# Attention scores: how the query-tile scores are placed in PSUM and scheduled on the tensor engine

A Trainium2 kernel in raw Bass, reviewed for correctness before it was run.

## The reference

~~~python
import jax, jax.numpy as jnp
from jax import lax
import numpy as np
D_MODEL = 1024
BATCH = 1
SEQ = 512
DEPTH = 1
HEAD_DIM = 64
MOBA_HEADS = 8
MOBA_BLOCK = 256
MOBA_TOPK = 3
SWA_Q_HEADS = 8
SWA_KV_HEADS = 2
SWA_WINDOW = 128
N_REL_BUCKETS = 32
REL_MAX_DISTANCE = 2048
D_FF = 4 * D_MODEL
Q_CHUNK = 128
NORM_EPS = 1e-6
MOBA_WIDTH = MOBA_HEADS * HEAD_DIM
SWA_Q_WIDTH = SWA_Q_HEADS * HEAD_DIM
SWA_KV_WIDTH = SWA_KV_HEADS * HEAD_DIM
N_ATTN_HEADS = MOBA_HEADS + SWA_Q_HEADS
IN_WIDTH = 3 * MOBA_WIDTH + SWA_Q_WIDTH + 2 * SWA_KV_WIDTH + 2 * D_MODEL
kernel_name = "hybrid_moba_swa_gated_block"
def rms_norm(x, g):
    xf = x.astype(jnp.float32)
    y = xf * lax.rsqrt(jnp.mean(xf * xf, axis=-1, keepdims=True) + NORM_EPS)
    return (y * g.astype(jnp.float32)).astype(x.dtype)
def rel_bucket(dist):
    n = jnp.maximum(dist, 0)
    exact = N_REL_BUCKETS // 2
    nf = jnp.maximum(n, 1).astype(jnp.float32)
    large = exact + (jnp.log(nf / exact) / np.float32(np.log(REL_MAX_DISTANCE / exact))
                     * (N_REL_BUCKETS - exact)).astype(jnp.int32)
    large = jnp.minimum(large, N_REL_BUCKETS - 1)
    return jnp.where(n < exact, n, large)
def moba_attention(q, k, v, bias_table):
    B, H, S, hd = q.shape
    nb = -(-S // MOBA_BLOCK)
    pad = nb * MOBA_BLOCK - S
    kp = jnp.pad(k, ((0, 0), (0, 0), (0, pad), (0, 0)))
    vp = jnp.pad(v, ((0, 0), (0, 0), (0, pad), (0, 0)))
    kb = kp.reshape(B, H, nb, MOBA_BLOCK, hd)
    vb = vp.reshape(B, H, nb, MOBA_BLOCK, hd)
    kmean = jnp.mean(kb.astype(jnp.float32), axis=3)
    gate = jnp.einsum('bhsd,bhnd->bhsn', q.astype(jnp.float32), kmean)
    qblk = jnp.arange(S) // MOBA_BLOCK
    past = jnp.arange(nb)[None, :] < qblk[:, None]
    gate = jnp.where(past[None, None], gate, -jnp.inf)
    n_sel = min(MOBA_TOPK, nb)
    _, sel = lax.top_k(gate, n_sel)
    sel_valid = sel < qblk[None, None, :, None]
    scale = HEAD_DIM ** -0.5
    n_chunks = S // Q_CHUNK
    q_c = q.reshape(B, H, n_chunks, Q_CHUNK, hd).transpose(2, 0, 1, 3, 4)
    sel_c = sel.reshape(B, H, n_chunks, Q_CHUNK, n_sel).transpose(2, 0, 1, 3, 4)
    val_c = sel_valid.reshape(B, H, n_chunks, Q_CHUNK, n_sel).transpose(2, 0, 1, 3, 4)
    b_ix = jnp.arange(B)[:, None, None, None]
    h_ix = jnp.arange(H)[None, :, None, None]
    h5 = jnp.arange(H)[None, :, None, None, None]
    offs = jnp.arange(MOBA_BLOCK)
    bias_t = bias_table.T.astype(jnp.float32)
    n_past = n_sel * MOBA_BLOCK
    def chunk(args):
        c, qc, sc, vc = args
        qpos = c * Q_CHUNK + jnp.arange(Q_CHUNK)
        kg = kb[b_ix, h_ix, sc]
        vg = vb[b_ix, h_ix, sc]
        lp = jnp.einsum('bhqd,bhqnkd->bhqnk', qc, kg).astype(jnp.float32) * scale
        kpos_p = sc[..., None] * MOBA_BLOCK + offs
        lp = lp + bias_t[h5, rel_bucket(qpos[None, None, :, None, None] - kpos_p)]
        lp = jnp.where(vc[..., None], lp, -jnp.inf)
        ob = (c * Q_CHUNK) // MOBA_BLOCK
        ko = lax.dynamic_index_in_dim(kb, ob, axis=2, keepdims=False)
        vo = lax.dynamic_index_in_dim(vb, ob, axis=2, keepdims=False)
        lo = jnp.einsum('bhqd,bhkd->bhqk', qc, ko).astype(jnp.float32) * scale
        d_o = qpos[:, None] - (ob * MOBA_BLOCK + offs)[None, :]
        lo = lo + bias_t[:, rel_bucket(d_o)][None]
        lo = jnp.where((d_o >= 0)[None, None], lo, -jnp.inf)
        logits = jnp.concatenate([lp.reshape(B, H, Q_CHUNK, n_past), lo], axis=-1)
        p = jax.nn.softmax(logits, axis=-1)
        out = (jnp.einsum('bhqk,bhqkd->bhqd', p[..., :n_past].astype(vg.dtype),
                          vg.reshape(B, H, Q_CHUNK, n_past, hd))
               + jnp.einsum('bhqk,bhkd->bhqd', p[..., n_past:].astype(vo.dtype), vo))
        return out.astype(q.dtype)
    outs = lax.map(chunk, (jnp.arange(n_chunks), q_c, sel_c, val_c))
    return outs.transpose(1, 2, 0, 3, 4).reshape(B, H, S, hd)
def swa_attention(q, k, v, sinks, bias_table):
    B, HQ, S, hd = q.shape
    HKV = k.shape[1]
    G = HQ // HKV
    W = SWA_WINDOW
    nb = S // W
    qb = q.reshape(B, HKV, G, nb, W, hd)
    kb = k.reshape(B, HKV, nb, W, hd)
    vb = v.reshape(B, HKV, nb, W, hd)
    zpad = ((0, 0), (0, 0), (1, 0), (0, 0), (0, 0))
    kband = jnp.concatenate([jnp.pad(kb, zpad)[:, :, :-1], kb], axis=3)
    vband = jnp.concatenate([jnp.pad(vb, zpad)[:, :, :-1], vb], axis=3)
    scale = HEAD_DIM ** -0.5
    logits = jnp.einsum('bkgnqd,bkncd->bkgnqc', qb, kband).astype(jnp.float32) * scale
    kj = jnp.arange(2 * W) - W
    dist = jnp.arange(W)[:, None] - kj[None, :]
    bias = bias_table.T.astype(jnp.float32)[:, rel_bucket(dist)].reshape(HKV, G, 1, W, 2 * W)
    in_win = (dist >= 0) & (dist < W)
    real = (jnp.arange(nb)[:, None] * W + kj[None, :]) >= 0
    mask = in_win[None] & real[:, None, :]
    logits = jnp.where(mask, logits + bias, -jnp.inf)
    sink = jnp.broadcast_to(sinks.astype(jnp.float32).reshape(1, HKV, G, 1, 1, 1),
                            logits.shape[:-1] + (1,))
    p = jax.nn.softmax(jnp.concatenate([logits, sink], axis=-1), axis=-1)[..., :-1]
    out = jnp.einsum('bkgnqc,bkncd->bkgnqd', p.astype(vband.dtype), vband)
    return out.reshape(B, HQ, S, hd).astype(q.dtype)
def _heads(t, n):
    B, S, _ = t.shape
    return t.reshape(B, S, n, HEAD_DIM).transpose(0, 2, 1, 3)
def _merge_heads(t):
    B, H, S, hd = t.shape
    return t.transpose(0, 2, 1, 3).reshape(B, S, H * hd)
def setup_inputs(seed: int = 0) -> dict:
    key = jax.random.key(seed)
    ks = jax.random.split(key, 20)
    f32 = jnp.float32
    nrm = lambda k, shape, s: jax.random.normal(k, shape, f32) * s
    return {
        "x": nrm(ks[0], (BATCH, SEQ, D_MODEL), 1.0),
        "rel_bias": nrm(ks[1], (N_REL_BUCKETS, N_ATTN_HEADS), 0.5),
        "g_mix": 1.0 + nrm(ks[2], (DEPTH, D_MODEL), 0.02),
        "w_in": nrm(ks[3], (DEPTH, D_MODEL, IN_WIDTH), D_MODEL ** -0.5),
        "b_gate": nrm(ks[4], (DEPTH, 2 * D_MODEL), 0.02),
        "q_norm_a": 1.0 + nrm(ks[5], (DEPTH, HEAD_DIM), 0.02),
        "k_norm_a": 1.0 + nrm(ks[6], (DEPTH, HEAD_DIM), 0.02),
        "q_norm_b": 1.0 + nrm(ks[7], (DEPTH, HEAD_DIM), 0.02),
        "k_norm_b": 1.0 + nrm(ks[8], (DEPTH, HEAD_DIM), 0.02),
        "sinks": nrm(ks[9], (DEPTH, SWA_Q_HEADS), 0.5),
        "w_branch_a": nrm(ks[10], (DEPTH, MOBA_WIDTH, D_MODEL), MOBA_WIDTH ** -0.5),
        "w_branch_b": nrm(ks[11], (DEPTH, SWA_Q_WIDTH, D_MODEL), SWA_Q_WIDTH ** -0.5),
        "w_out": nrm(ks[12], (DEPTH, D_MODEL, D_MODEL), D_MODEL ** -0.5),
        "g_ffn": 1.0 + nrm(ks[13], (DEPTH, D_MODEL), 0.02),
        "w_ff1": nrm(ks[14], (DEPTH, D_MODEL, D_FF), D_MODEL ** -0.5),
        "w_ff2": nrm(ks[15], (DEPTH, D_FF, D_MODEL), D_FF ** -0.5),
    }
def reference(x, rel_bias, g_mix, w_in, b_gate, q_norm_a, k_norm_a, q_norm_b, k_norm_b,
              sinks, w_branch_a, w_branch_b, w_out, g_ffn, w_ff1, w_ff2):
    bias_a = rel_bias[:, :MOBA_HEADS]
    bias_b = rel_bias[:, MOBA_HEADS:]
    splits = np.cumsum([MOBA_WIDTH, MOBA_WIDTH, MOBA_WIDTH, SWA_Q_WIDTH,
                        SWA_KV_WIDTH, SWA_KV_WIDTH, D_MODEL]).tolist()
    for l in range(DEPTH):
        h = rms_norm(x, g_mix[l])
        proj = h @ w_in[l]
        qa, ka, va, qb, kb, vb, ga, gb = jnp.split(proj, splits, axis=-1)
        qa = rms_norm(_heads(qa, MOBA_HEADS), q_norm_a[l])
        ka = rms_norm(_heads(ka, MOBA_HEADS), k_norm_a[l])
        va = _heads(va, MOBA_HEADS)
        qb = rms_norm(_heads(qb, SWA_Q_HEADS), q_norm_b[l])
        kb = rms_norm(_heads(kb, SWA_KV_HEADS), k_norm_b[l])
        vb = _heads(vb, SWA_KV_HEADS)
        ya = _merge_heads(moba_attention(qa, ka, va, bias_a))
        yb = _merge_heads(swa_attention(qb, kb, vb, sinks[l], bias_b))
        gate_a = jax.nn.sigmoid((ga + b_gate[l, :D_MODEL]).astype(jnp.float32)).astype(x.dtype)
        gate_b = jax.nn.sigmoid((gb + b_gate[l, D_MODEL:]).astype(jnp.float32)).astype(x.dtype)
        merged = gate_a * (ya @ w_branch_a[l]) + gate_b * (yb @ w_branch_b[l])
        x = x + merged @ w_out[l]
        h2 = rms_norm(x, g_ffn[l])
        x = x + jnp.square(jax.nn.relu(h2 @ w_ff1[l])) @ w_ff2[l]
    return x
_drawn_inputs = setup_inputs
def setup_inputs(seed=0):
    import zlib
    import numpy as np
    out = dict(_drawn_inputs(seed))
    spreads = {}
    factors = {'g_mix': 8.0,
     'b_gate': 8.0,
     'q_norm_a': 8.0,
     'k_norm_a': 8.0,
     'q_norm_b': 8.0,
     'k_norm_b': 8.0,
     'sinks': 29.841,
     'g_ffn': 8.669}
    for name, (base, spread) in spreads.items():
        noise = np.random.default_rng([zlib.crc32(name.encode()), seed]).standard_normal(out[name].shape)
        drawn = base * np.exp(spread * noise) if base else spread * noise
        out[name] = __import__('jax').numpy.asarray(drawn.astype(out[name].dtype))
    for name, factor in factors.items():
        out[name] = (out[name] * factor).astype(out[name].dtype)
    return out
~~~

## The kernel before

This version passed the check below.

Parts that the change does not touch are left out, as marked.

~~~python
import numpy as np
import concourse.bass as bass
from concourse import mybir
from contextlib import ExitStack
D, S, HD, DFF = 1024, 512, 64, 4096
P = 128
KT = D // P
QT = S // P
NBUCKET, MAXDIST, WINDOW = 32, 2048, 128
EPS = 1e-6
MASK = -1e30
NH = 16
KV_B, V_B = 0, 5
N_QKV, N_GATE, N_BRANCH, N_OUT = 18, 16, 8, 8
G_GATE = N_QKV
G_BRANCH = G_GATE + N_GATE
G_OUT = G_BRANCH + N_BRANCH
G_FF = G_OUT + N_OUT
CHUNKS = 4
PER_CHUNK = 16
N_SLABS = G_FF + CHUNKS * PER_CHUNK
LATE = G_BRANCH + 2
LOOP_FROM = LATE + 2
RAW, WS = 4, 2
FIRST = 2
N_REST = KT // FIRST - 1
WARM_UP = 10
QKV_KIND = ["k", "q", "q", "q", "q", "v"] + ["k", "q"] * 4 + ["v"] * 4
QKV_TILE = [0, 1, 2, 3, 4, 0] + [5, 9, 6, 10, 7, 11, 8, 12] + [1, 2, 3, 4]
K_SLAB = {t: g for g, t in enumerate(QKV_TILE) if QKV_KIND[g] == "k"}
Y_B, Y_A = 1, 9
C_MIX, C_FFN, C_BGATE, C_NORM, C_SINK, N_PAR = 0, 8, 16, 32, 36, 44
T_A, T_B, N_TAB = 0, 640, 1024
STEPS = 4 * NH // 2
def norm_column(slab):
    return C_NORM + (0 if slab < V_B else 2) + (QKV_KIND[slab] == "q")
def build(nc, x_t, slabs, params, table, onehot, tab_dram, out):
    F32, R = mybir.dt.float32, mybir.dt.float32r
    ALU, ACT = mybir.AluOpType, mybir.ActivationFunctionType
    ctx = ExitStack()
    with ctx:
        def sb(name, shape, dt):
            return ctx.enter_context(nc.sbuf_tensor(name, shape, dt))
        def sem(name):
            return ctx.enter_context(nc.semaphore(name))
        w_raw = sb("w_raw", [P, RAW, D], F32)
        w_hi, w_lo = sb("w_hi", [P, WS, D], R), sb("w_lo", [P, WS, D], R)
        x_hi, x_lo = sb("x_hi", [P, KT, S], R), sb("x_lo", [P, KT, S], R)
        qk_hi, qk_lo = sb("qk_hi", [P, 13, S], R), sb("qk_lo", [P, 13, S], R)
        v_parts = sb("v_parts", [P, 5, QT, 4, HD], R)
        store = sb("store", [P, 16, S], F32)
        pt_hi, pt_lo = sb("pt_hi", [P, QT, S], R), sb("pt_lo", [P, QT, S], R)
        y_both = sb("y_both", [P, S], F32)
        probs = sb("probs", [P, 4, S], F32)
        bias_m = sb("bias_m", [P, 4, S], F32)
        r_all = sb("r_all", [P, S], F32)
        ident = sb("ident", [P, P], F32)
# ... lines 58 to 62 left out
        bank = [ctx.enter_context(nc.psum_tensor(f"bank{i}", [P, 512], F32)) for i in range(8)]
# ... lines 64 to 70 left out
        pre_v = store[:, 10, :]
        tab = bias_m[0:NH, 0:2, :].rearrange("p a n -> p (a n)")
        hot = probs[0:NBUCKET + 1, 0:2, :].rearrange("p a n -> p (a n)")
        tabw = probs[0:NBUCKET + 1, 2, 0:NH]
        tmp_a, tmp_b = probs[:, 0, :], probs[:, 1, :]
        arrived = [sem(f"slab_arrived{i}") for i in range(RAW)]
        x_arrived = [sem(f"x_arrived{i}") for i in range(KT)]
# ... lines 78 to 87 left out
        x_hi_ready, x_lo_ready = sem("x_hi_ready"), sem("x_lo_ready")
        xsq_ready, xsum_ready = sem("xsq_ready"), sem("xsum_ready")
        first_arrived = [sem("first_arrived0"), sem("first_arrived1")]
        first_ready = sem("first_ready")
        rest_ready = sem("rest_ready")
        ms_done, ms_ready, r_root_ready, r_ready = (sem(n) for n in ("ms_done", "ms_ready", "r_root_ready", "r_ready"))
        tab_done, tab_copied = sem("tab_done"), sem("tab_copied")
        pre_ready, pre_v_ready = sem("pre_ready"), sem("pre_v_ready")
        sq_ready, ss_done, ss_read = sem("sq_ready"), sem("ss_done"), sem("ss_read")
        sq_lo_ready = sem("sq_lo_ready")
        root_ready, fix_ready = sem("root_ready"), sem("fix_ready")
        qk_hi_ready, qk_lo_ready = sem("qk_hi_ready"), sem("qk_lo_ready")
        vt_done, v_hi_ready, v_lo_ready = sem("vt_done"), sem("v_hi_ready"), sem("v_lo_ready")
        scores_done, max_ready = sem("scores_done"), sem("max_ready")
        sink_ready, exp_ready = sem("sink_ready"), sem("exp_ready")
        rec_ready, probs_ready = sem("rec_ready"), sem("probs_ready")
        pt_done, pt_hi_ready, pt_lo_ready = sem("pt_done"), sem("pt_hi_ready"), sem("pt_lo_ready")
        pv_done, y_part_ready, y_sum_ready = sem("pv_done"), sem("y_part_ready"), sem("y_sum_ready")
        y_hi_ready, y_lo_ready = sem("y_hi_ready"), sem("y_lo_ready")
        gate_ready = sem("gate_ready")
        part_ready, m_ready = sem("part_ready"), sem("m_ready")
        m_hi_ready, m_lo_ready = sem("m_hi_ready"), sem("m_lo_ready")
        x2_arrived = [sem(f"x2_arrived{i}") for i in range(KT)]
        x1_hi_ready, x1_lo_ready = sem("x1_hi_ready"), sem("x1_lo_ready")
        x1sq_ready, x1sum_ready = sem("x1sq_ready"), sem("x1sum_ready")
        ms2_done, ms2_ready, r2_ready = sem("ms2_done"), sem("ms2_ready"), sem("r2_ready")
        relu_ready, u_hi_ready, u_lo_ready = sem("relu_ready"), sem("u_hi_ready"), sem("u_lo_ready")
        scaled_ready, rest_sum_ready = sem("scaled_ready"), sem("rest_sum_ready")
        out_ready = sem("out_ready")
        half_done = sem("half_done")
        def qk_count(slab):
            return sum(kind != "v" for kind in QKV_KIND[:slab])
        def v_count(slab):
            return sum(kind == "v" for kind in QKV_KIND[:slab])
        def read(g):
            return g - N_QKV + 1
        def acc(g):
            return bank[{3: 5, 4: 6, 5: 7}.get(g, g % 3)]
        N_QK, N_V = qk_count(N_QKV), v_count(N_QKV)
        def key_tiles(i, qt):
            return QT - 1 - qt, min(2, qt + 1) if i < 8 else qt + 1
        HEADS = [slice(0, HD), slice(HD, P)]
        def units(step):
            p, qt = step // QT, QT - 1 - step % QT
            return [(2 * step + e, 2 * p + e, e, qt) for e in range(2)]
        def q_tile(i):
            return (1 + i // 2) if i < 8 else (Y_A + i // 2 - 4)
        def k_tile(i):
            return 0 if i < 8 else 5 + i // 2 - 4
        def y_tile(p):
            return (Y_B + p) if p < 4 else (Y_A + p - 4)
        def branch_banks(n):
            return (bank[3], bank[1]) if n % 2 else (bank[0], bank[4])
        def y_bank(e):
            return bank[2] if e else bank[7]
        def y_part(i):
            return store[0:HD, 14 + i % 2, :] if i < NH - 4 else bias_m[0:HD, i % 2, :]
        HALF_TOKENS = [slice(0, S // 2), slice(S // 2, S)]
        block = ctx.enter_context(nc.Block())
        @block.sync
        def _(sp):
            def load_slab(g):
                if g >= RAW:
                    if g < RAW + 2:
                        sp.wait_ge(first_ready, g - RAW + 1)
                    if g > RAW:
                        sp.wait_ge(w_lo_ready, g - RAW)
                    else:
                        sp.wait_ge(rest_ready, N_REST)
                sp.dma_start(w_raw[:, g % RAW, :], slabs[g]).then_inc(arrived[g % RAW], 16)
            def load_first(g):
                sp.dma_start(w_raw[:, g, 0:FIRST * P], slabs[g][:, 0:FIRST * P]).then_inc(first_arrived[g], 16)
            def load_rest(g):
                sp.dma_start(w_raw[:, g, FIRST * P:D], slabs[g][:, FIRST * P:D]).then_inc(arrived[g], 16)
            def load_bias(i):
                if i >= 4:
                    sp.wait_ge(max_ready, 8 * (i // 2 - 1))
                else:
                    sp.wait_ge(tab_stored, 16)
                at, n = (T_B, 2 * P) if i < 8 else (T_A, S)
                src = bass.AP(tensor=tab_dram.tensor, offset=i * N_TAB + at, ap=[[1, P], [1, n]])
                sp.dma_start(bias_m[:, i % 4, 0:n], src).then_inc(bias_arrived[i % 4], 16)
            sp.dma_start(par[:, :], params).then_inc(par_arrived, 16)
            for k in range(KT):
                sp.dma_start(store[:, k, :], x_t[k]).then_inc(x_arrived[k], 16)
                if k == 0:
                    load_first(0)
                if k == 1:
                    load_rest(0)
            load_first(1)
            load_rest(1)
            sp.dma_start(hot, onehot).then_inc(tab_arrived, 16)
            sp.dma_start(tabw[0:NBUCKET, :], table).then_inc(tab_arrived, 16)
            for g in range(2, G_FF):
# ... lines 182 to 184 left out
                if g == 16:
                    for i in range(4):
                        load_bias(i)
                if g >= G_GATE + 7 and (g - G_GATE - 3) % 2 == 0 and g - G_GATE - 3 < NH:
                    load_bias(g - G_GATE - 3)
                    load_bias(g - G_GATE - 2)
# ... lines 191 to 210 left out
        def _(pool):
# ... lines 212 to 219 left out
            for g in range(2):
                pool.wait_ge(w_hi_ready, 2 * g + 2)
                for k in range(FIRST, KT, FIRST):
                    part = slice(P * k, P * (k + FIRST))
                    pool.tensor_tensor(w_lo[:, g, part], w_raw[:, g, part], w_hi[:, g, part].bitcast(F32),
                                       ALU.subtract).then_inc(w_lo_ready if g and k + FIRST == KT else rest_ready, 1)
            def qk_split_lo(g):
                t, n = QKV_TILE[g], qk_count(g)
                pool.wait_ge(qk_hi_ready, n + 1)
                pool.tensor_tensor(qk_lo[:, t, :], pre[n % 2], qk_hi[:, t, :].bitcast(F32),
                                   ALU.subtract).then_inc(qk_lo_ready, 1)
            def normalise(step):
                for u, i, e, qt in units(step):
                    n = P * key_tiles(i, qt)[1]
                    pool.wait_ge(rec_ready, step + 1)
                    pool.tensor_scalar(probs[:, u % 4, 0:n], probs[:, u % 4, 0:n], rec[:, u % 8:u % 8 + 1], 1.0,
                                       ALU.mult, ALU.mult).then_inc(probs_ready, 1)
            def y_lo(p):
                pool.wait_ge(y_hi_ready, p + 1)
                pool.tensor_tensor(qk_lo[:, y_tile(p), :], y_both[:, :], qk_hi[:, y_tile(p), :].bitcast(F32),
                                   ALU.subtract).then_inc(y_lo_ready, 1)
            for s in range(2, G_GATE + 2):
                split_lo(s, s + 3)
                g = s - 4 if s <= V_B + 3 else s - 3
                if 0 <= g < N_QKV and QKV_KIND[g] != "v":
                    qk_split_lo(g)
            for step in range(STEPS + 1):
                if step >= 1:
                    normalise(step - 1)
                if step >= 3 and step % 2:
                    s = G_GATE + 2 + (step - 3) // 2
                    split_lo(s, s + 3)
                if step >= 8 and step % 4 == 0:
                    y_lo(step // 4 - 2)
            split_lo(G_BRANCH + 1, G_BRANCH + 4)
# ... lines 255 to 259 left out
        def _(act):
            def split_hi(g, c=None):
                at = 0 if c is None else c * PER_CHUNK
                act.wait_ge(arrived[g % RAW], 16 * (g // RAW + 1) + (0 if c is None else c * (16 * PER_CHUNK // RAW)))
                if g >= WS:
                    act.wait_ge(slab_done, at + (g - WS + 1))
                act.activation(w_hi[:, g % WS, :], w_raw[:, g % RAW, :], ACT.Copy).then_inc(w_hi_ready, 1)
            def hi_part(g, part, loaded):
# ... lines 268 to 302 left out
            def qkv_hi(g):
                t = QKV_TILE[g]
                if QKV_KIND[g] != "v":
                    act.wait_ge(pre_ready, qk_count(g) + 1)
                    n = qk_count(g) % 2
                    act.activation(qk_hi[:, t, :], pre[n], ACT.Copy).then_inc(qk_hi_ready, 1)
                else:
                    act.wait_ge(vt_done, v_count(g) + 1)
                    act.activation(v_parts[:, t, :, 0::2, :],
                                   bank[5][:, :].rearrange("p (t e d) -> p t e d", t=QT, e=2),
                                   ACT.Copy).then_inc(v_hi_ready, 1)
            def qkv_root(g):
# ... lines 315 to 363 left out
            def probs_t_hi(step):
                for u, i, e, qt in units(step):
                    nk = key_tiles(i, qt)[1]
                    act.wait_ge(pt_done, u + 1)
                    act.activation(pt_hi[:, u % 4, 0:P * nk], bank[5 + e][:, 0:P * nk], ACT.Copy).then_inc(pt_hi_ready, 1)
            def gate(n):
                for j in (n, 8 + n):
# ... lines 371 to 379 left out
            def y_hi(p):
                act.wait_ge(y_sum_ready, 2 * p + 2)
                act.activation(qk_hi[:, y_tile(p), :], y_both[:, :], ACT.Copy).then_inc(y_hi_ready, 1)
            act.wait_ge(par_ready, 3)
            for step in range(STEPS + 2):
                if step == 0:
                    exps(0)
                    qkv_hi(N_QKV - 1)
                if step >= 2:
                    probs_t_hi(step - 2)
                if step >= 2 and step % 2 == 0:
                    split_hi(G_GATE + 2 + (step - 2) // 2)
                if step >= 6 and step % 4 == 2:
                    y_parts(step // 4 - 1)
                if step >= 6 and step % 4 == 3:
                    y_hi(step // 4 - 1)
                if 0 < step < STEPS:
                    exps(step)
            act.preload_act_table(ACT.Sigmoid)
# ... lines 399 to 407 left out
            for n in range(N_OUT):
                act.wait_ge(acc_read, read(G_OUT + n))
                act.activation(qk_hi[:, n, :], store[:, n, :], ACT.Copy,
                               scale=par[:, C_FFN + n:C_FFN + n + 1]).then_inc(x1_hi_ready, 1)
                split_hi(G_OUT + n + 2)
                if n >= 3:
                    act.wait_ge(x1sum_ready, n - 2)
                act.activation((tmp_a, tmp_b)[n % 2] if n else r_all[:, :], store[:, n, :],
                               ACT.Square).then_inc(x1sq_ready, 1)
            def up(j, c, last=False):
                g = G_FF + j
                at = c * PER_CHUNK
                act.wait_ge(slab_done, at + (g + 1))
                act.activation(tmp_a, bank[g % 2][:, :], ACT.Relu).then_inc(relu_ready, 1)
                if isinstance(c, int):
                    split_hi(g + 2 + c * PER_CHUNK)
                else:
                    split_hi(g + 2, c)
                act.wait_ge(acc_read, at + read(g))
                act.activation(x_hi[:, j, :], tmp_b, ACT.Copy).then_inc(u_hi_ready, 1)
            act.wait_ge(x1sum_ready, N_OUT - 1)
# ... lines 429 to 438 left out
        def _(dve):
            dve.memset(ones[:, :], 1.0 / D).then_inc(const_ready, 1)
            for a in range(2):
                for b in range(2):
                    last = dve.memset(head_ones[HD * a:HD * (a + 1), HD * b:HD * (b + 1)].bitcast(F32),
                                      1.0 / HD if a == b else 0.0)
            last.then_inc(const_ready, 1)
            dve.memset(tabw[NBUCKET:NBUCKET + 1, :], MASK).then_inc(const_ready, 1)
            dve.wait_ge(par_arrived, 16)
# ... lines 448 to 513 left out
                                             in1=fix, op0=ALU.mult, op1=ALU.mult).then_inc(pre_ready, 1)
            def v_scale(g):
                if QKV_KIND[g] == "v":
                    n = v_count(g)
                    dve.wait_ge(slab_done, g + 1)
                    dve.wait_ge(r_ready, 2)
                    if n:
                        dve.wait_ge(v_lo_ready, n)
                    dve.tensor_tensor(pre_v[:, ::-1], acc(g)[:, :], r_all[:, :], ALU.mult).then_inc(pre_v_ready, 1)
            def v_split_lo(g):
                if QKV_KIND[g] == "v":
                    t = QKV_TILE[g]
                    dve.wait_ge(v_hi_ready, v_count(g) + 1)
                    dve.tensor_tensor(v_parts[:, t, :, 1::2, :],
                                      bank[5][:, :].rearrange("p (t e d) -> p t e d", t=QT, e=2),
                                      v_parts[:, t, :, 0::2, :].bitcast(F32),
                                      ALU.subtract).then_inc(v_lo_ready, 1)
            for g in range(N_QKV):
                if g and QKV_KIND[g - 1] == "v":
                    v_split_lo(g - 1)
                v_scale(g)
                early = g <= 4 or g == 7
                if not early:
                    qk_refine(g - 1)
                qk_split_squares(g)
                if g and early:
                    qk_refine(g - 1)
                if g:
                    qk_norm(g - 1)
                qk_mean(g)
                if g == V_B - 1:
                    dve.wait_ge(r_root_ready, 3)
                    refine(r_all[:, :], r_root, r_root_sq, r_inv_sq, r_ready, 2)
                if g == 9:
                    dve.wait_ge(tab_done, 1)
                    dve.tensor_copy(tab[:, 0:S], bank[7][0:NH, :]).then_inc(tab_copied, 1)
                    dve.tensor_copy(tab[:, S:N_TAB], bank[6][0:NH, :]).then_inc(tab_copied, 1)
            def scores_max(u, i, e, qt):
                n = P * key_tiles(i, qt)[1]
                dve.wait_ge(scores_done, u + 1)
                if qt == QT - 1:
                    dve.wait_ge(bias_arrived[i % 4], 16 * (i // 4 + 1))
                if u >= 4:
                    dve.wait_ge(pt_done, u - 3)
                dve.tensor_tensor_reduce(
                    out=probs[:, u % 4, 0:n], in0=bank[3 + e][:, 0:n], in1=bias_m[:, i % 4, 0:n],
                    scale=-1.0, scalar=par[:, C_SINK + i:C_SINK + i + 1] if i < 8 else 3e38,
                    op0=ALU.add, op1=ALU.min, accum_out=neg[:, u % 8:u % 8 + 1]).then_inc(max_ready, 1)
            def reciprocals(step):
                dve.wait_ge(exp_ready, 2 * step + 2)
                c = 2 * step % 8
                dve.reciprocal(rec[:, c:c + 2], den[:, c:c + 2]).then_inc(rec_ready, 1)
            def probs_t_lo(u, i, e, qt):
                n = P * key_tiles(i, qt)[1]
                dve.wait_ge(pt_hi_ready, u + 1)
                dve.tensor_tensor(pt_lo[:, u % 4, 0:n], bank[5 + e][:, 0:n], pt_hi[:, u % 4, 0:n].bitcast(F32),
                                  ALU.subtract).then_inc(pt_lo_ready, 1)
            def gate_scale(j):
                dve.wait_ge(slab_done, G_GATE + j + 1)
                dve.tensor_tensor(store[:, j, :], bank[j % 2][:, :], r_all[:, :],
                                  ALU.mult).then_inc(acc_read, 1)
            def y_sums(p):
                for i in (2 * p, 2 * p + 1):
                    dve.wait_ge(y_part_ready, i + 1)
                    if p:
                        dve.wait_ge(y_lo_ready, p)
                    dve.tensor_tensor(y_both[HEADS[i % 2], :], y_bank(i % 2)[0:HD, :], y_part(i),
                                      ALU.add).then_inc(y_sum_ready, 1)
            def y_lo(p):
                dve.wait_ge(y_hi_ready, p + 1)
                dve.tensor_tensor(qk_lo[:, y_tile(p), :], y_both[:, :], qk_hi[:, y_tile(p), :].bitcast(F32),
                                  ALU.subtract).then_inc(y_lo_ready, 1)
            dve.wait_ge(par_ready, 3)
            for step in range(STEPS + 2):
                if 0 < step <= STEPS:
                    reciprocals(step - 1)
                for e in range(2):
                    if step >= 2:
                        probs_t_lo(*units(step - 2)[e])
                    if step < STEPS:
                        scores_max(*units(step)[e])
                    if step == 0 and e == 1:
                        v_split_lo(N_QKV - 1)
                if step >= 2 and step % 2 == 0:
                    gate_scale((step - 2) // 2)
                if step >= 6 and step % 4 == 2:
                    y_sums(step // 4 - 1)
            y_sums(NH // 2 - 1)
            y_lo(NH // 2 - 1)
            for n in range(N_BRANCH):
                g = G_BRANCH + n
# ... lines 605 to 623 left out
            for n in range(N_OUT):
# ... lines 625 to 630 left out
                dve.wait_ge(x1_hi_ready, n + 1)
                dve.scalar_tensor_tensor(out=qk_lo[:, n, :], in0=store[:, n, :],
                                         scalar=par[:, C_FFN + n:C_FFN + n + 1],
                                         in1=qk_hi[:, n, :].bitcast(F32), op0=ALU.mult,
                                         op1=ALU.subtract).then_inc(x1_lo_ready, 1)
                if n:
# ... lines 637 to 684 left out
        def _(pe):
            def products(out_, pairs, start, stop):
                last = None
                for a, (wh, wl, xh, xl) in enumerate(pairs):
                    first, end = start and a == 0, stop and a == len(pairs) - 1
                    pe.matmul(out_, wh, xh, start=first, stop=False)
                    pe.matmul(out_, wh, xl, start=False, stop=False)
                    last = pe.matmul(out_, wl, xh, start=False, stop=end)
                return last
            def weight(g, kt):
                c = slice(P * kt, P * kt + P)
                return w_hi[:, g % WS, c], w_lo[:, g % WS, c]
            def slab_part(g, acc, moving, kts, start=True, stop=True):
                return products(acc[:, :], [weight(g, kt) + moving(kt) for kt in kts], start, stop)
            def from_x(kt):
                return x_hi[:, kt, :], x_lo[:, kt, :]
            def from_qk(kt):
                return qk_hi[:, kt, :], qk_lo[:, kt, :]
            def head_norm_sum(g):
                n = qk_count(g)
# ... lines 705 to 710 left out
            def v_transpose(g):
                pe.wait_ge(pre_v_ready, v_count(g) + 1)
                if v_count(g):
                    pe.wait_ge(v_lo_ready, v_count(g))
                for t in range(QT):
                    last = pe.transpose(bank[5][:, P * t:P * t + P], pre_v[:, P * t:P * t + P], ident[:, :])
                last.then_inc(vt_done, 1)
            def after(g):
                if QKV_KIND[g] == "v":
# ... lines 720 to 727 left out
            def mean_square(total, out_):
                return pe.matmul(out_[:, :], ones[:, :].to_broadcast([P, P]), total, start=True, stop=True)
            pe.wait_ge(const_ready, 1)
            for _ in range(WARM_UP):
                pe.matmul(bank[7][:, 0:P], ones[:, :].to_broadcast([P, P]), ones[:, :].to_broadcast([P, P]), start=True, stop=True)
            pe.wait_ge(const_ready, 3)
            pe.wait_ge(ident_ready, 2)
            AFTER = {2: 7, 3: 6, 4: 5, 5: 6, 6: 7, 7: 7, 8: 5, 9: 4, 10: 4, 11: 4, 12: 4, 13: 4, 14: 4}
            for g in range(N_QKV):
                if g > 1:
                    pe.wait_ge(w_lo_ready, g)
                if g > 8:
                    qkv_read(g - 3)
                elif g > 5:
                    qkv_read(g - 6)
                if g == 4:
                    pe.wait_ge(ms_ready, 1)
                for kt in range(KT):
                    if g < 2:
                        if kt < FIRST:
                            pe.wait_ge(first_ready, g + 1)
                        elif g and kt >= KT - FIRST:
                            pe.wait_ge(w_lo_ready, 1)
                        else:
                            pe.wait_ge(rest_ready, N_REST * g + kt // FIRST)
                    if g == 0:
                        pe.wait_ge(x_lo_ready, kt + 1)
                    last = slab_part(g, acc(g), from_x, [kt], kt == 0, kt == KT - 1)
                    if g == 2 and kt == 2:
                        pe.wait_ge(xsum_ready, KT - 1)
                        mean_square(x_sum, bank[6]).then_inc(ms_done, 1)
                        after(0)
                    if g == 8 and kt == 6:
                        pe.wait_ge(tab_arrived, 32)
                        qkv_read(4)
                        qkv_read(5)
                        pe.matmul(bank[7][0:NH, :], tabw, hot[:, 0:S], start=True, stop=True)
                        pe.matmul(bank[6][0:NH, :], tabw, hot[:, S:N_TAB], start=True,
                                  stop=True).then_inc(tab_done, 1)
                    if g == V_B + 1 and kt == 5:
                        qkv_read(3)
                    if g >= 2 and kt == AFTER.get(g, 3 if QKV_KIND[g - 1] != "v" else 5):
                        after(g - 1)
                last.then_inc(slab_done, 1)
            def scores(step):
                if step:
                    pe.wait_ge(max_ready, 2 * step)
                for a in range(3):
                    for u, i, e, qt in units(step):
                        k0, nk = key_tiles(i, qt)
                        q = (qk_lo if a == 1 else qk_hi)[HEADS[e], q_tile(i), P * qt:P * qt + P]
                        k = (qk_lo if a == 2 else qk_hi)[HEADS[e], k_tile(i), P * k0:P * (k0 + nk)]
                        last = pe.matmul(bank[3 + e][:, 0:P * nk], q, k, start=(a == 0), stop=(a == 2))
                        if a == 2:
                            last.then_inc(scores_done, 1)
            def probs_transpose(step):
                for u, i, e, qt in units(step):
                    pe.wait_ge(probs_ready, u + 1)
                    if u >= 2:
                        pe.wait_ge(pt_lo_ready, u - 1)
                    for j in range(key_tiles(i, qt)[1]):
                        last = pe.transpose(bank[5 + e][:, P * j:P * j + P], probs[:, u % 4, P * j:P * j + P],
                                            ident[:, :])
                    last.then_inc(pt_done, 1)
            def values(step):
                for u, i, e, qt in units(step):
                    pe.wait_ge(pt_lo_ready, u + 1)
                    if qt == QT - 1 and i >= 2:
                        pe.wait_ge(y_sum_ready, i - 1)
                    v = 0 if i < 8 else 1 + i // 2 - 4
                    k0, nk = key_tiles(i, qt)
                    qs = slice(P * qt, P * qt + P)
                    for j in range(nk):
                        part = slice(P * j, P * j + P)
                        both = v_parts[:, v, k0 + j, 2 * e:2 * e + 2, :].rearrange("p a d -> p (a d)")
                        pe.matmul(y_bank(e)[:, qs], both, pt_hi[:, u % 4, part], start=(j == 0), stop=False,
                                  skip_group_check=True)
                        last = pe.matmul(y_bank(e)[0:HD, qs], v_parts[:, v, k0 + j, 2 * e, :], pt_lo[:, u % 4, part],
                                         start=False, stop=(j == nk - 1), skip_group_check=True)
                    if qt == 0:
                        last.then_inc(pv_done, 1)
            def gate_part(j, kts, stop):
                g = G_GATE + j
                if kts[0] == 0:
                    pe.wait_ge(w_lo_ready, g)
                    if j < 2:
                        qkv_read(g - 3)
                    else:
                        pe.wait_ge(acc_read, read(g - 2))
                last = slab_part(g, bank[j % 2], from_x, kts, kts[0] == 0, stop)
                if stop:
                    last.then_inc(slab_done, 1)
            pe.wait_ge(qk_lo_ready, N_QK)
            for step in range(STEPS):
                if step >= 2:
                    probs_transpose(step - 2)
                scores(step)
                kts = [0, 1, 2, 3] if step % 2 == 0 else [4, 5, 6, 7]
                gate_part(step // 2, kts, step % 2 == 1)
                if step == 0:
# ... lines 828 to 832 left out
            def branch_b(n, kts=(0, 1, 2, 3)):
                g = G_BRANCH + n
                if kts[0] == 0:
# ... lines 836 to 838 left out
                    elif n == 1:
                        pe.wait_ge(max_ready, 2 * STEPS)
                    else:
                        pe.wait_ge(acc_read, read(g - 2))
                slab_part(g, branch_banks(n)[0], lambda kt: from_qk(Y_B + kt), kts, kts[0] == 0, kts[-1] == 3)
            def branch_a(n, kts):
                last = slab_part(G_BRANCH + n, branch_banks(n)[1], lambda kt: from_qk(Y_A + kt - 4), kts,
                                 kts[0] == 4, kts[-1] == 7)
                if kts[-1] == 7:
                    last.then_inc(slab_done, 1)
            probs_transpose(STEPS - 2)
            branch_b(0)
            values(STEPS - 2)
            probs_transpose(STEPS - 1)
            pe.wait_ge(max_ready, 2 * STEPS)
            pe.wait_ge(y_lo_ready, NH // 2 - 1)
            branch_a(0, [4, 5, 6])
            values(STEPS - 1)
            branch_b(1)
            pe.wait_ge(acc_read, read(G_BRANCH - 1))
# ... lines 859 to 865 left out
            for n in range(N_OUT):
# ... lines 867 to 870 left out
                for kt in range(KT):
                    if n == 0:
                        pe.wait_ge(m_lo_ready, kt + 1)
                    last = slab_part(g, bank[5 + n % 2], from_x, [kt], kt == 0, kt == KT - 1)
                last.then_inc(slab_done, 1)
            def feed_forward(c, last_chunk=False):
                at = c * PER_CHUNK
                for j in range(8):
                    g = G_FF + j
                    pe.wait_ge(w_lo_ready, at + g)
                    pe.wait_ge(acc_read, at + read(g - 2))
                    for kt in range(KT):
                        if j == 0:
                            pe.wait_ge(x1_lo_ready, kt + 1)
                        last = slab_part(g, bank[g % 2], from_qk, [kt], kt == 0, kt == KT - 1)
                    last.then_inc(slab_done, 1)
                for n in range(8):
                    g = G_FF + 8 + n
                    pe.wait_ge(w_lo_ready, at + g)
                    pe.wait_ge(acc_read, at + read(g - 2))
                    if last_chunk and n == 7:
                        for part, b, done in zip(HALF_TOKENS, (g % 2, 2), (half_done, slab_done)):
                            last = products(bank[b][:, part], [weight(g, kt) + tuple(a[:, part] for a in from_x(kt))
                                                                   for kt in range(KT)], True, True)
                            last.then_inc(done, 1)
                        break
                    for kt in range(KT):
                        if n == 0:
                            pe.wait_ge(u_lo_ready, c * 8 + (kt + 1))
                        last = slab_part(g, bank[g % 2], from_x, [kt], kt == 0, kt == KT - 1)
                    last.then_inc(slab_done, 1)
            with pe.Fori(0, CHUNKS - 1) as c:
                feed_forward(c)
# ... lines 904 to 906 left out
def rel_bucket(n):
# ... lines 908 to 910 left out
    large = exact + (np.log(nf / np.float32(exact)) / np.float32(np.log(MAXDIST / exact))
                     * np.float32(NBUCKET - exact)).astype(np.int32)
    return np.where(n < exact, n, np.minimum(large, NBUCKET - 1))
def distance_onehot():
    hot = np.zeros((NBUCKET + 1, N_TAB), np.float32)
    for at, n, limit in ((T_A, T_B, S), (T_B, N_TAB - T_B, WINDOW)):
        d = np.arange(n) - (P - 1)
        row = np.where((d >= 0) & (d < limit), rel_bucket(d), NBUCKET)
        hot[row, at + np.arange(n)] = 1.0
    return hot
def as_slabs(w):
    n = w.shape[1] // P
    return w.reshape(KT, P, n, P).transpose(2, 1, 0, 3).reshape(n, P, D)
def kernel(**inputs):
    import concourse.bacc as bacc
# ... lines 926 to 929 left out
    wa = 8 * HD
    at = np.cumsum([0, wa, wa, wa, wa, 2 * HD, 2 * HD, D])
    qa, ka, va, qb, kb, vb, ga, gb = (w_in[:, i:j] for i, j in zip(at, [*at[1:], w_in.shape[1]]))
    qb = qb.reshape(D, 8, HD)[:, order_b].reshape(D, wa)
    ka, qa = ka.reshape(D, 4, P), qa.reshape(D, 4, P)
# ... lines 935 to 942 left out
    def columns(v):
        return v.reshape(-1, P).T
    def twice(v):
        return np.tile(v.reshape(-1, 1), (2, 1))
    params = np.concatenate(
        [columns(a["g_mix"]), columns(a["g_ffn"]), columns(a["b_gate"]), twice(a["k_norm_b"]),
         twice(a["q_norm_b"]), twice(a["k_norm_a"]), twice(a["q_norm_a"]),
         np.tile(a["sinks"].reshape(1, 8)[:, order_b], (P, 1))], axis=1)
# ... lines 951 to 958 left out
    aps = [nc.dram_tensor(k, v.shape, F32, kind="ExternalInput").ap() for k, v in arrays.items()]
    tab_dram = nc.dram_tensor("tab_dram", (NH, N_TAB), F32, kind="Internal").ap()
    out = nc.dram_tensor("out", (KT, P, S), F32, kind="ExternalOutput").ap()
# ... lines 962 to 965 left out
~~~

## The change

The score products of two consecutive steps are issued together wherever both fit side by side in one PSUM bank. The tensor engine then waits for the row-max pass once per pair instead of once per step, and the second step's scores are ready when VectorE comes for them. `scores_at` gives each query tile its column range in `bank[3 + e]`, starting at the lower or the upper half. `score_steps` says which steps are issued at a given trip, leaving the two wide tiles of the full-width heads unpaired.

~~~diff
--- before.py
+++ after.py
@@ -129,8 +129,15 @@
         HEADS = [slice(0, HD), slice(HD, P)]
         def units(step):
             p, qt = step // QT, QT - 1 - step % QT
             return [(2 * step + e, 2 * p + e, e, qt) for e in range(2)]
+        def scores_at(i, e, qt):
+            at = S // 2 if (qt % 2 == 0 if i < 8 else qt == 0) else 0
+            return bank[3 + e][:, at:at + P * key_tiles(i, qt)[1]]
+        def score_steps(step):
+            if STEPS // 2 <= step and step % QT < 2:
+                return (step,)
+            return (step, step + 1) if step % 2 == 0 else ()
         def q_tile(i):
             return (1 + i // 2) if i < 8 else (Y_A + i // 2 - 4)
         def k_tile(i):
             return 0 if i < 8 else 5 + i // 2 - 4
@@ -555,9 +562,9 @@
                     dve.wait_ge(bias_arrived[i % 4], 16 * (i // 4 + 1))
                 if u >= 4:
                     dve.wait_ge(pt_done, u - 3)
                 dve.tensor_tensor_reduce(
-                    out=probs[:, u % 4, 0:n], in0=bank[3 + e][:, 0:n], in1=bias_m[:, i % 4, 0:n],
+                    out=probs[:, u % 4, 0:n], in0=scores_at(i, e, qt), in1=bias_m[:, i % 4, 0:n],
                     scale=-1.0, scalar=par[:, C_SINK + i:C_SINK + i + 1] if i < 8 else 3e38,
                     op0=ALU.add, op1=ALU.min, accum_out=neg[:, u % 8:u % 8 + 1]).then_inc(max_ready, 1)
             def reciprocals(step):
                 dve.wait_ge(exp_ready, 2 * step + 2)
@@ -769,18 +776,20 @@
                     if g >= 2 and kt == AFTER.get(g, 3 if QKV_KIND[g - 1] != "v" else 5):
                         after(g - 1)
                 last.then_inc(slab_done, 1)
             def scores(step):
-                if step:
+                steps = score_steps(step)
+                if step and steps:
                     pe.wait_ge(max_ready, 2 * step)
-                for a in range(3):
-                    for u, i, e, qt in units(step):
-                        k0, nk = key_tiles(i, qt)
-                        q = (qk_lo if a == 1 else qk_hi)[HEADS[e], q_tile(i), P * qt:P * qt + P]
-                        k = (qk_lo if a == 2 else qk_hi)[HEADS[e], k_tile(i), P * k0:P * (k0 + nk)]
-                        last = pe.matmul(bank[3 + e][:, 0:P * nk], q, k, start=(a == 0), stop=(a == 2))
-                        if a == 2:
-                            last.then_inc(scores_done, 1)
+                for of in steps:
+                    for a in range(3):
+                        for u, i, e, qt in units(of):
+                            k0, nk = key_tiles(i, qt)
+                            q = (qk_lo if a == 1 else qk_hi)[HEADS[e], q_tile(i), P * qt:P * qt + P]
+                            k = (qk_lo if a == 2 else qk_hi)[HEADS[e], k_tile(i), P * k0:P * (k0 + nk)]
+                            last = pe.matmul(scores_at(i, e, qt), q, k, start=(a == 0), stop=(a == 2))
+                            if a == 2:
+                                last.then_inc(scores_done, 1)
             def probs_transpose(step):
                 for u, i, e, qt in units(step):
                     pe.wait_ge(probs_ready, u + 1)
                     if u >= 2:
~~~

## The check

The check is the build for the chip, then a run in the instruction-level simulator with its race detector on. The run must end, and the outputs must be finite and agree with the reference within bounds. The ways it can end:

A. it passes
B. a data race: two accesses to the same memory (SBUF, PSUM or DRAM) that nothing orders, a PSUM bank conflict among them
C. a semaphore race: a wait that different increments can meet, or an increment or clear that is not ordered with a wait and can change what the wait sees
D. deadlock or hang: instructions wait on each other for ever, whether the build finds the cycle, the simulator stops, or the run times out
E. NaN or inf turns up in an output or on the way
F. wrong values: finite, but they differ from the reference by more than the check allows
G. a read of memory that was never written or still holds another tile's data, or an access out of bounds
H. the build refuses the kernel: no space, an operand or instruction that the hardware rules do not allow, or a check of the builder such as low-precision accumulation
I. the chip stops the program with an error

## The review, before the run

**Columns.** `qt` runs 3, 2, 1, 0 over four steps.
- For `i < 8`, `nk` is 2, 2, 2, 1. The ranges are 0:256, 256:512, 0:256, 256:384, so partners are disjoint and inside the 512 columns.
- For `i >= 8`, `nk` is 4, 3, 2, 1. The ranges are 0:512, 0:384, 0:256, 256:384, and only the last two are paired.
- Writer and reader both use `scores_at(i, e, qt)`, and its width equals `n`. Safe.

**Coverage.** `STEPS` is 32.
- Steps 0 to 15 form eight pairs.
- From step 16, residues 0 and 1 are single, and 18/19, 22/23, 26/27, 30/31 are paired.
- Every step is issued exactly once and in unit order, so `scores_done` still reaches `u + 1` for unit `u`. Safe.

**Reuse between issues.** `pe.wait_ge(max_ready, 2 * step)` is kept whenever something is issued, so all earlier maxima have left the banks. Step 2 waits for 4 and step 18 for 36. The later users of banks 3 and 4 wait for `2 * STEPS`. Safe.

**Deadlock.** `scores(4)` needs `max_ready` 8. Units 6 and 7 need `pt_done` 3 and 4, which come from `probs_transpose(1)`, issued earlier in PE's step 3. The same offset holds for later pairs. No cycle found.

**Operands and bias.** All Q and K tiles are complete after `pe.wait_ge(qk_lo_ready, N_QK)`. Y overwrites a Q tile only after that head pair's value products, which follow its scores. The bias slots still follow `max_ready`. `probs` is written by VectorE's max pass, still guarded by `pt_done`. Safe.

**Accumulation groups.** With `for of in steps` outermost, the first step's group closes (`stop=(a == 2)`) before the partner's `start=(a == 0)`. The Trainium skill's PSUM page says such a start clears written bits over the whole bank but leaves the data. `values` already starts several column ranges in one bank and reads them later. Safe for values.

**Reads inside a pair, the doubtful place.** Take step 0. PE's order is:
1. u0 to bank 3 and u1 to bank 4, for a = 0 and then a = 1.
2. u0 at a = 2 into bank 3, which raises `scores_done` to 1.
3. u1 at a = 2 into bank 4, which raises it to 2.
4. u2 at a = 0 into `bank[3][:, 256:512]`, u3 into bank 4, and so on for four more matmuls.

VectorE's unit 0 needs only `dve.wait_ge(scores_done, u + 1)`, that is 1. It then reads `bank[3][:, 0:256]` over all 128 partitions. PE has no wait between items 3 and 4, because `max_ready` is tested once, before the pair. The three matmuls of u2 into bank 3 are therefore unordered with unit 0's read of bank 3. Units 1 and 3 meet in bank 4 the same way. Twelve pairs have this shape.

The bytes are disjoint, but the bank and all four quadrants are shared. The PSUM page says a TensorE write against a VectorE read in one bank and quadrant is a collision even at disjoint columns, and that the hardware does not stall it. Before the change, `max_ready >= 2 * step` ordered every write of a bank after the previous read.

The rest of the kernel respects this. The last feed-forward slab sends its token halves to different banks, `(g % 2, 2)`, so that one half can be read while the other is written. The probability transposes alternate banks and wait for `pt_lo_ready`.

VectorE may sometimes be late, since `reciprocals(step - 1)` waits for ScalarE. At step 0 nothing of that kind comes first, and lateness is not an order. Raising `scores_done` only after the whole pair, or using separate banks per partner, would close it.

**Least trust:** the early `last.then_inc(scores_done, 1)` inside the pair, with both partners in `bank[3 + e]`. The remaining doubt is whether the race detector works per bank or per byte.

Chances: A 0.16, B 0.76, C 0.01, D 0.02, E 0.01, F 0.01, G 0.01, H 0.01, I 0.01.

Forecast: B

## The result

The version failed with a data race.

~~~text
PsumBankConflict: PSUM bank conflict (core 0): DVE READ(bank3) and the earlier PE WRITE(bank3) both use PSUM bank 3, partitions 0-31, and nothing orders them: the earlier instruction is PE instruction #498 and engine DVE is only synchronized with PE instructions through #492. Two engines may not access one 2048-byte PSUM bank within the same 32-partition quadrant at the same time, reads included and whether or not their bytes overlap (here partitions 0-127 on PE and 0-127 on DVE): the bank is one single-ported RAM per partition and the hardware does not arbitrate. On trn2 the NEFF runs to completion and NRT reports TRAINIUM_NC_ERROR_TYPE_PSUM_COLLISION (NRT_EXEC_COMPLETED_WITH_ERR, code 1004), a colliding read can return corrupted data and a colliding Activation or DVE write is mostly dropped; measured for every pairing of a PE write, an Activation read or write and a DVE read or write in one block, clean across quadrants and across banks. Order the two with a semaphore wait, or put them on different banks. (neuron-cc's scheduler fences such pairs, in a pass concourse does not run; Tile serializes the accesses to each PSUM bank.)
Prior Instruction I-3475 :  PE Matmult out=[dt.float32@bank3_set+256:[[512, 128], [1, 256]]] in=[dt.float32r@qk_lo_set+128:[[6656, 64], [1, 256]], dt.float32r@qk_hi_set+768:[[6656, 64], [1, 128]]] start_tensor_calc=False stop_tensor_calc=True tile_size=(64, 128) tile_position=(0, 0)  update:S[scores_done]++1
Current Instruction I-2032 : DVE TENSOR_TENSOR_REDUCE_ADD_MIN wait:S[bias_arrived0]>=16 out=[dt.float32@probs_set:[[2048, 128], [1, 256]], dt.float32@softmax_set:[[24, 128], [1, 1]]] in=[dt.float32@bank3_set:[[512, 128], [1, 256]], dt.float32@bias_m_set:[[2048, 128], [1, 256]], dt.float32@par_set+36:[[44, 128], [1, 1]], -1] isa_opcode=174 verify=True op_name=TENSOR_TENSOR_REDUCE_ADD_MIN rd1_en=True subdim=0 shape=CustomDveShape.TTSS imm2=0.0 row=1 perf_max=0 stateful=False 
~~~

## The repair

A later version passed the same check. Against the failing version:

~~~diff
--- before.py
+++ after.py
@@ -551,19 +551,20 @@
                 if g == V_B - 1:
                     dve.wait_ge(r_root_ready, 3)
                     refine(r_all[:, :], r_root, r_root_sq, r_inv_sq, r_ready, 2)
                 if g == 9:
                     dve.wait_ge(tab_done, 1)
                     dve.tensor_copy(tab[:, 0:S], bank[7][0:NH, :]).then_inc(tab_copied, 1)
                     dve.tensor_copy(tab[:, S:N_TAB], bank[6][0:NH, :]).then_inc(tab_copied, 1)
             def scores_max(u, i, e, qt):
                 n = P * key_tiles(i, qt)[1]
-                dve.wait_ge(scores_done, u + 1)
+                step = u // 2
+                dve.wait_ge(scores_done, u + 3 if len(score_steps(step)) == 2 else u + 1)
                 if qt == QT - 1:
                     dve.wait_ge(bias_arrived[i % 4], 16 * (i // 4 + 1))
                 if u >= 4:
                     dve.wait_ge(pt_done, u - 3)
                 dve.tensor_tensor_reduce(
                     out=probs[:, u % 4, 0:n], in0=scores_at(i, e, qt), in1=bias_m[:, i % 4, 0:n],
                     scale=-1.0, scalar=par[:, C_SINK + i:C_SINK + i + 1] if i < 8 else 3e38,
                     op0=ALU.add, op1=ALU.min, accum_out=neg[:, u % 8:u % 8 + 1]).then_inc(max_ready, 1)
             def reciprocals(step):
~~~

## Why

The fault is the pairing in `scores`, together with a wait in `scores_max` that was not moved with it. `at = S // 2 if (qt % 2 == 0 if i < 8 else qt == 0) else 0` puts the second step of a pair in the upper half of the same `bank[3 + e]`. `for of in steps` issues both steps with only one `pe.wait_ge(max_ready, 2 * step)`, placed before the pair. The increment `last.then_inc(scores_done, 1)` still comes unit by unit, and the reader still waits with `dve.wait_ge(scores_done, u + 1)`.

The operands identify both instructions.
- The VectorE read takes `bank3_set` from column 0, width 256, with `bias_m_set` at 0, `par_set+36` (`C_SINK + 0`) and `probs_set` at 0. Unit 4 would show the same, but the instruction also waits for `bias_arrived0`, which the code does at qt = 3 only. That is unit 0: i = 0, qt = 3.
- The PE write goes to `bank3_set+256`. Its query is at `qk_hi_set+768`, which is tile 1, column 256, so qt = 2. Its key is at `qk_lo_set+128`, so a = 2 and `k0` = 1. That is the last matmul of unit 2, in step 1.

The instruction numbers fit. Unit 0's a = 2 matmul raises `scores_done` to 1, and this is the point to which VectorE is ordered, #492. Counting on in code order:
- #493 is unit 1 at a = 2.
- #494 and #495 are units 2 and 3 at a = 0.
- #496 and #497 are units 2 and 3 at a = 1.
- #498 is unit 2 at a = 2.

So #494, #496 and #498 all write bank 3 with nothing ordering them against unit 0's read. The tool names the last of them as an earlier instruction, so in this run the read came after that write in the simulator's order. It came late by timing only, and no semaphore guaranteed it.

The column ranges 0:256 and 256:512 do not overlap, and that does not help. The rule in the message is per bank and 32-partition quadrant, and both instructions cover partitions 0-127.

The repair changes one wait: `dve.wait_ge(scores_done, u + 3 if len(score_steps(step)) == 2 else u + 1)`. For the first step of a pair, `u + 3` is the increment of unit `u + 2`, the partner in the same bank: unit 0 waits for unit 2 in bank 3, and unit 1 for unit 3 in bank 4. For the second step `score_steps` returns an empty tuple, so `u + 1` remains, and that unit's own last matmul is the bank's last write of the pair. Single steps also keep `u + 1`.

The next write into the bank is still held by `max_ready`, so the other direction was already ordered.

The largest of the changed waits is at step 30: units 60 and 61 wait for 63 and 64, and `scores_done` ends at 64. PE waits for nothing inside a pair, so the later wait adds no cycle.

This is a cure: a semaphore now orders every write of the pair in a bank before the first read of that bank. It delays that read until the partner's matmuls are done. The line `step = u // 2` only serves the new condition. The column layout and the PE loop are unchanged by the repair and had no other fault that this check found.

The evidence does not settle whether the two accesses ever coincided in simulated time. It also does not show the speed of either version.

## On a chip

It can do harm on a chip: the Trainium skill's PSUM page says a TensorE write and a VectorE read in one bank and quadrant at the same time raise `PSUM_COLLISION` (status 1004), even at disjoint columns, and mostly return wrong data to the reader. Whether the timing on a chip would make these two meet is not shown by any run here.

## The review in hindsight

The review was right in both cause and letter. The deciding step was listing PE's order inside the first pair and setting it against `dve.wait_ge(scores_done, u + 1)`: "The three matmuls of u2 into bank 3 are therefore unordered with unit 0's read of bank 3." The tool named the third of those three. The review also did not let the disjoint column ranges close the question, but carried it on to bank and quadrant.

Its remaining doubt, "whether the race detector works per bank or per byte", is now answered for two engines in PSUM: per bank and quadrant, by the message's own wording.

The remark on step 0 that "nothing of that kind comes first" speaks of waits like the one in `reciprocals`, and leaves one of another kind unmentioned. Unit 0 also waits for `bias_arrived[0]`, a wait the reported instruction carries, so VectorE can be late there too. In the run the read did come after the write. This does not change the verdict, since the review also said that lateness is not an order.

## What to carry to other kernels

When work for several consumers is batched into one PSUM bank, a wait for the reader's own item may no longer protect it: ask which later writes go to the same bank before the producer's next wait. Check order per bank and 32-partition quadrant, not per byte, since accesses by two engines to disjoint columns can still collide. If a producer's wait moves from every step to every pair, while both steps write one bank and quadrant and the increments still come unit by unit, the consumer's wait has to cover the last write of that pair in that bank.
